# A change to a kernel

A Trainium2 kernel in raw Bass. Each change is traced through the code before it is run; then its result is given, and at the end why.

## The inputs

From the reference program:

~~~python
D_MODEL = 1024
BATCH = 1
SEQ = 256
DEPTH = 2
N_A_LAYERS = max(1, DEPTH // 2)
N_B_LAYERS = DEPTH - N_A_LAYERS
D_RNN = 1536
N_RNN_BLOCKS = 16
RNN_BLOCK = D_RNN // N_RNN_BLOCKS
CONV_WIDTH = 4
RGLRU_C = 8.0
D_FF = -(-8 * D_MODEL // (3 * 256)) * 256
N_HEADS = 16
N_KV_GROUPS = 4
HEADS_PER_GROUP = N_HEADS // N_KV_GROUPS
D_QK = 96
D_V = 64
ROPE_DIMS = D_QK // 4
ROPE_THETA = 500000.0
CMP_BLOCK = 32
CMP_STRIDE = 16
CMP_HIDDEN = 256
SEL_BLOCK = 64
SEL_TOPK = 8
WINDOW = 512
Q_BLOCK = 128
N_BRANCH = 3
EPS = 1e-6
N_MIXERS = 2
N_A = (DEPTH + 1) // N_MIXERS
N_B = DEPTH // N_MIXERS
S5_WIDTH = D_MODEL
S5_GROUP = 16
S5_GROUPS = S5_WIDTH // S5_GROUP
S5_STATE = 64
S5_CHUNK = 128
S5_DT_MIN = 1e-3
S5_DT_MAX = 1e-1
N_HEADS_2 = 8
HEAD_DIM = D_MODEL // N_HEADS_2
ATTN_WIDTH = N_HEADS_2 * HEAD_DIM
MOBA_BLOCK = 256
MOBA_TOPK = 3
ROT_DIM = HEAD_DIM // 4
D_FF_2 = 2816
MACARON_WEIGHT = 0.5
_drawn_inputs = setup_inputs
def setup_inputs(seed=0):
    out = dict(first_inputs(seed))
    for name, value in second_inputs(seed + 1).items():
        if name != "x":
            out[name + "_2"] = value
    return out
def setup_inputs(seed=0):
    import zlib
    import numpy as np
    out = dict(_drawn_inputs(seed))
    spreads = {}
    factors = {'norm_g': 3.683,
     'a_conv_b': 3.6,
     'a_b_ra': 8.0,
     'a_b_ix': 8.0,
     'kv_norm_g': 8.0,
     'cmp_pos_k': 8.0,
     'cmp_pos_v': 3.093,
     'b_gate_bias': 8.0,
     'ffn_norm_2': 3.506,
     'mix_norm_2': 5.904,
     's5_a_re_2': 8.0,
     's5_b_re_2': 2.892,
     's5_b_im_2': 2.913,
     's5_c_re_2': 2.963,
     's5_c_im_2': 2.906,
     'moba_q_norm_2': 8.0,
     'moba_k_norm_2': 8.0}
    for name, (base, spread) in spreads.items():
        noise = np.random.default_rng([zlib.crc32(name.encode()), seed]).standard_normal(out[name].shape)
        drawn = base * np.exp(spread * noise) if base else spread * noise
        out[name] = __import__('jax').numpy.asarray(drawn.astype(out[name].dtype))
    for name, factor in factors.items():
        out[name] = (out[name] * factor).astype(out[name].dtype)
    return out
~~~

## The kernel

This version passes the check below. Parts that the changes do not touch are left out, as marked.

~~~python
from contextlib import ExitStack
import numpy as np
import concourse.bass as bass
import concourse.mybir as mybir
ALU = mybir.AluOpType
ACT = mybir.ActivationFunctionType
AX = mybir.AxisListType
F32 = mybir.dt.float32
F32R = mybir.dt.float32r
I32 = mybir.dt.int32
P = 128
T = 256
D = 1024
KT = D // P
# ... lines 15 to 19 left out
GT = 3
# ... lines 21 to 42 left out
ST = 32
CH = 64
LC = T // CH
POW = LC + 1
# ... lines 47 to 60 left out
def layer_plan():
    return [
        dict(kind="rglru", gain="norm_00", scale=1.0),
        dict(kind="ffn", gain="norm_01", scale=1.0),
        dict(kind="nsa", gain="kv", scale=1.0),
        dict(kind="ffn", gain="norm_11", scale=1.0),
        dict(kind="final", gain=None, scale=1.0),
        dict(kind="ffn", gain="ffn_00", scale=0.5),
        dict(kind="s5", gain="mix_0", scale=1.0),
        dict(kind="ffn", gain="ffn_01", scale=0.5),
        dict(kind="ffn", gain="ffn_10", scale=0.5),
        dict(kind="moba", gain="mix_1", scale=1.0),
        dict(kind="ffn", gain="ffn_11", scale=0.5),
# ... lines 74 to 82 left out
def number_phases(phases):
    units, at = [], {k: 0 for k in HALF}
    hg = 0
    for n, ph in enumerate(phases):
        ph["u0"] = len(units)
        ph["norm"] = ph["hw"] = n
        ph["hg"] = hg if ph["gain"] else None
        hg += ph["gain"] is not None
        ph["next"] = phases[n + 1]["gain"] if n + 1 < len(phases) else None
        ph["next_hg"] = hg
# ... lines 93 to 97 left out
    ffns, after = [], False
    for ph in phases:
# ... lines 100 to 102 left out
        after = after or ph["kind"] == "nsa"
    ffns[0]["prep"] = ffns[1]["tables"] = True
    return units
def two_blocks(nc, ins, out, phases):
    units = number_phases(phases)
    n_halves = 2 * len(units)
    with ExitStack() as ctx:
        def sem(name):
            return ctx.enter_context(nc.semaphore(name))
# ... lines 112 to 132 left out
        hg_hi = sb("hg_hi", [P, KT, T], F32R)
        hg_lo = sb("hg_lo", [P, KT, T], F32R)
# ... lines 135 to 143 left out
        rstd = sb("rstd", [P, T])
# ... lines 145 to 160 left out
        bank = [nc.alloc_psum_tensor(f"bank{b}", [P, 512], F32) for b in range(8)]
# ... lines 162 to 186 left out
        for ph in phases:
# ... lines 188 to 245 left out
        na.at = max(na.at, early.at)
# ... lines 247 to 333 left out
        for ph in phases:
# ... lines 335 to 339 left out
        class Attention:
# ... lines 341 to 352 left out
            def step(self, n):
# ... lines 354 to 359 left out
            def o_tile(self, group, b):
                tiles = slice(2 * group, 2 * group + 2) if self.nsa else slice(4 * group, 4 * group + 4)
                return tiles, slice(P * b, P * b + P)
# ... lines 363 to 368 left out
        for ph in phases:
# ... lines 370 to 374 left out
        s5_ident = s5_par[:, 3 * ST + CH:3 * ST + CH + P]
        s5_skip = s5_par[:, 3 * ST + CH + P:3 * ST + CH + 2 * P]
# ... lines 377 to 384 left out
        bp_s = [prep.sb(f"bp{i}", [P, 2, 4, LC, 32]) for i in range(2)]
# ... lines 386 to 394 left out
        u_s = s5.sb("u_s", [P, KT, T])
        over_u4 = s5.at
        u4_s = s5.sb("u4_s", [P, KT, 4, CH])
# ... lines 398 to 402 left out
        glu = s5_late.sb("glu", [P, 2, KT, T], F32R)
        out_hi, out_lo = glu[:, 0], glu[:, 1]
        sig_s = s5_late.sb("sig_s", [P, 2, 2, T])
        s5_par_in = sem("s5_par_in")
        turn_made = sem("turn_made")
        lam_made = sem("lam_made")
        powers_made = sem("powers_made")
        pool_step = sem("pool_step")
        cb_in = [sem(f"cb_in{i}") for i in range(2)]
        cp_made = sem("cp_made")
        bp_made = sem("bp_made")
        prep_done = sem("prep_done")
        ba_kept = sem("ba_kept")
        k_made = sem("k_made")
        ba_spilled = [sem(f"ba_spilled{i}") for i in range(2)]
        ca_spilled = [sem(f"ca_spilled{i}") for i in range(2)]
        k_spilled = [sem(f"k_spilled{i}") for i in range(2)]
        turns_pool = sem("turns_pool")
        abs_made = sem("abs_made")
        table_made = sem("table_made")
        ba_in = [sem(f"ba_in{i}") for i in range(3)]
        ca_in = [sem(f"ca_in{i}") for i in range(4)]
# ... lines 425 to 435 stand in the diff
        gated = sem("gated")
        outhi_made = sem("outhi_made")
        outlo_made = sem("outlo_made")
        ba_dram = nc.dram_tensor("s5_ba", (KT, P, 2 * 4 * P), F32, kind="Internal").ap()
        ca_dram = nc.dram_tensor("s5_ca", (KT, P, 2 * 4 * P), F32, kind="Internal").ap()
        k_dram = nc.dram_tensor("s5_kernel", (KT * P, P), F32, kind="Internal").ap()
        def z_banks(r):
            return (bank[0], bank[1]) if r % 2 == 0 else (bank[2], bank[3])
        def y_bank(r):
            return bank[(7, 4)[r % 2]]
        def by_chunk(x):
            return x.rearrange("p k (c s) -> p k c s", s=LC)
        block = ctx.enter_context(nc.Block())
        @block.sync
        def _(sp):
            def load(unit, it=0, row_step=0):
                kind, row = units[unit]
                size = 2 * HALF[kind]
                if unit >= RAW:
                    sp.wait_ge(lo_made, 2 * (unit - RAW) + 2 + 2 * row_step * it)
                src = ins[kind]
                if row_step:
                    src = src[bass.ds(row + row_step * it, 1)].rearrange("a p n -> p (a n)")
                else:
                    src = src[row]
# ... lines 461 to 483 left out
        def _(pool):
# ... lines 485 to 593 left out
            def s5_weights(ph):
# ... lines 595 to 605 left out
                for kt in range(KT):
                    i = kt % 2
                    tiles = slice(4 * kt, 4 * kt + 4)
# ... lines 609 to 621 left out
                    shape = [P, 4, LC - 1, 32]
                    b_re, b_im = (bp_s[i][:, part, :, 0:1, :].broadcast_to(shape) for part in range(2))
                    w_re, w_im = (w[:, tiles, :, None].broadcast_to(shape) for w in (lp_re, lp_im))
                    out_re, out_im = bp_s[i][:, 0, :, 1:LC, :], bp_s[i][:, 1, :, 1:LC, :]
                    tmp = prep_tmp[:, :, 0:LC - 1, :]
# ... lines 627 to 635 left out
            def load_m(r):
                k_rows = k_dram.rearrange("(a c) n -> c a n", c=32)
                for row in range(LC):
                    pool.dma_start(m_slot[r % 2][32 * row:32 * row + 32, :, 32 * (LC - 1 - row):P],
                                   k_rows[:, 8 * r:8 * r + 8, 0:32 * (row + 1)]).then_inc(m_in[r % 2], 16)
# ... lines 641 to 703 left out
        def _(act):
            act.dma_start(vec[:, :], ins["vec"]).then_inc(consts_in, 16)
            act.dma_start(h[:, :, :], ins["x"]).then_inc(x_in, 16)
            def split_hi(half, it=0):
# ... lines 708 to 714 left out
                act.activation(w_hi[s][:, 0:n], raw[r][:, c * n:(c + 1) * n], ACT.Copy).then_inc(hi_made, 1)
            def make_hg_hi(gain_name, m):
                act.activation(hg_hi[:, m, :], h[:, m, :], ACT.Copy, scale=gain(gain_name, m)).then_inc(hghi_made, 1)
# ... lines 718 to 738 left out
            def ffn_phase(ph):
                half0 = 2 * ph["u0"]
                pairs0 = PAIRS * ph["f"]
                def pair(p, it=0):
# ... lines 743 to 752 left out
                    act.activation(hid_hi[:, bass.ds(p * 2 * T + 4 * T * it, 2 * T)] if p else hid_hi[:, 0:2 * T],
                                   hid_f[:, :], ACT.Copy).then_inc(hidhi_made, 1)
# ... lines 755 to 767 left out
            def keep_weights(kt):
# ... lines 769 to 775 left out
                for part in range(2):
                    act.activation(ba_sb[i][:, part, :, :], bank[5 + part][:, :].rearrange("p (q n) -> p q n", q=4), ACT.Copy)\
# ... lines 778 to 782 left out
            def rglru_phase(ph):
                half0 = 2 * ph["u0"]
                def gates(g):
# ... lines 786 to 799 left out
                    if g == 0:
                        act.activation(minus_sp8[:, :], sp4[:, :], ACT.Copy, scale=-2.0).then_inc(rexp_made, 1)
                        act.wait_ge(rexp_made, 1)
                    for q in range(GT):
                        act.activation(rec_s[:, GT * g + q, :], r[:, q, :], ACT.Exp,
                                       scale=minus_sp8[:, GT * g + q:GT * g + q + 1]).then_inc(rexp_made, 1)
                    act.wait_ge(rexp_made, GT * g + GT + 1)
                    for q in range(GT):
                        act.activation(r[:, q, :], r[:, q, :], ACT.Tanh,
                                       scale=sp4[:, GT * g + q:GT * g + q + 1]).then_inc(tanh_made, 1)
                    act.wait_ge(tanh_made, GT * g + GT)
                    act.activation(rt[:, :, :], r[:, :, :], ACT.Sqrt).then_inc(rroot_made, 1)
                def hi_of_rec(g):
# ... lines 813 to 815 left out
                    act.activation(rec_hi[:, GT * g:GT * g + GT, :], rec_f(g), ACT.Copy).then_inc(rechi_made, 1)
                for j in range(2 * RT):
# ... lines 818 to 820 left out
                    if j > RT and j % 2:
# ... lines 822 to 824 left out
                        act.activation(y, y, ACT.Gelu_apprx_tanh).then_inc(y_made, 1)
# ... lines 826 to 833 left out
            def attention(att, after_first=None):
                def exps(n):
                    job, branch, group, b, keys = att.step(n)
# ... lines 837 to 841 left out
                def keep(n):
                    job, branch, group, b, keys = att.step(n)
# ... lines 844 to 847 left out
                    for kt in range(b + 1):
                        act.activation(att.prob_t[n % 2][:, kt, :, :], bank[5 + kt][:, :].rearrange("p (i q) -> p i q", i=4),
                                       ACT.Copy).then_inc(prob_kept, 1)
                def hi_of_o(job):
# ... lines 852 to 855 left out
                    act.activation(att.o_hi[:, tiles, tokens], bank[(7, 4)[job % 2]][:, 0:width].rearrange("p (a q) -> p a q", q=P),
                                   ACT.Copy).then_inc(ohi_made, 1)
# ... lines 858 to 867 left out
            def nsa_phase(ph):
                half0 = 2 * ph["u0"]
                base = proj_n["nsa"]
                def hi_of_blocks(dst, src, made):
                    act.wait_ge(blk_made, made)
                    act.activation(dst[:, :, :], src[:, :, :], ACT.Copy).then_inc(blkhi_made, 1)
                for j in range(52):
# ... lines 875 to 878 left out
                    if 2 <= j < 10:
                        act.activation(hq_hi[:, j - 2, :], h[:, j - 2, :], ACT.Copy, scale=gain("norm_10", j - 2)).then_inc(hqhi_made, 1)
# ... lines 881 to 884 left out
                    if j == 33:
                        for side in range(2):
                            act.wait_ge(half_used, half0 + 26 + 8 * side)
                            act.activation(hid_t[:, side, :], bank[side][0:NG * NC, 0:T], ACT.Gelu_apprx_tanh).then_inc(cmp_gelu, 1)
                    if j == 44:
                        s5_lambda()
                    if j >= 34 and j < 50 and j % 2:
                        u = (j - 34) // 2
                        act.wait_ge(proj_read, base + 11 + u + 1)
                        act.activation(qr_s[0:96, 2 * u:2 * u + 2, :], q_s[0:96, 2 * u:2 * u + 2, :], ACT.Copy).then_inc(q_copied, 1)
# ... lines 895 to 898 left out
                def compressed_probs():
                    for b in range(2):
                        act.wait_ge(pc_turned, b + 1)
                        act.activation(prob_c[:, b, :, :], bank[5 + b][:, :].rearrange("p (g q) -> p g q", g=NG), ACT.Copy).then_inc(pc_kept, 1)
                attention(Attention("nsa"), compressed_probs)
                project(ph, half0 + 52, 1)
            def moba_phase(ph):
                half0 = 2 * ph["u0"]
                for j in range(24):
# ... lines 908 to 911 left out
                    if j < 16 and j % 2:
# ... lines 913 to 916 left out
                        act.activation(qk_sq[u % 2][:, :, :], qk_f[u % 2][:, :, :], ACT.Square).then_inc(qksq_made, 1)
                        act.activation(qk_s[:, 2 * u:2 * u + 2, :], qk_f[u % 2][:, :, :], ACT.Copy,
                                       scale=gain("q_gain" if u < 4 else "k_gain", 0)).then_inc(q_copied, 1)
                    if j == 17:
                        act.wait_ge(qkms_made, 8)
                        act.activation(qk_rms[:, :, :], bank[5][:, 0:32].rearrange("p (b n) -> p b n", b=2), ACT.Sqrt,
                                       bias=eps[:, :], scale=float(D // P)).then_inc(qkrms_made, 1)
                attention(Attention("moba"))
                project(ph, half0 + 24, 1)
            def s5_lambda():
                act.wait_ge(turn_made, 1)
                act.wait_ge(pool_const, 3)
                act.activation(s5_lim[:, :], s5_turn[:, :], ACT.Sin, scale=TWO_PI).then_inc(lam_made, 1)
                act.activation(s5_lre[:, :], s5_tmp[:, :], ACT.Sin, scale=-TWO_PI, bias=half_pi[:, :]).then_inc(lam_made, 1)
            def s5_table():
                act.wait_ge(turns_pool, 1)
                act.activation(cos_t[:, :, :], sin_t[:, :, :], ACT.Abs).then_inc(abs_made, 1)
                act.wait_ge(abs_made, 1)
                act.activation(sin_t[:, :, :], sin_t[:, :, :], ACT.Sin, scale=TWO_PI).then_inc(table_made, 1)
                act.activation(cos_t[:, :, :], cos_t[:, :, :], ACT.Sin, scale=-TWO_PI, bias=half_pi[:, :]).then_inc(table_made, 1)
                act.activation(decay[:, :, 1:CH], mag4[:, :, None].broadcast_to([P, ST, CH - 1]), ACT.Copy).then_inc(table_made, 1)
            def s5_phase(ph):
                half0 = 2 * ph["u0"]
# ... lines 940 to 969 stand in the diff
                for mp in range(4):
                    split(12 + mp, 13 + mp)
                    act.wait_ge(half_used, half0 + 13 + mp)
                    if mp >= 2:
                        act.wait_ge(gated, mp - 1)
                    for mm in range(2):
                        act.activation(sig_s[:, mp % 2, mm, :], bank[GLU_BANKS[2 * mp + mm]][:, 0:T], ACT.Sigmoid).then_inc(glu_sig, 1)
                    act.wait_ge(gated, mp + 1)
                    act.activation(out_hi[:, 2 * mp:2 * mp + 2, :], u_s[:, 2 * mp:2 * mp + 2, :], ACT.Copy).then_inc(outhi_made, 1)
                project(ph, half0 + 16, 1)
            act.wait_ge(x_in, 16)
            act.wait_ge(consts_in, 16)
            for m in range(KT):
                make_hg_hi(phases[0]["gain"], m)
                if m == 0:
                    split_hi(0)
            for half in range(1, SPLIT):
                split_hi(half)
            for ph in phases:
                if ph["kind"] == "ffn":
                    ffn_phase(ph)
                elif ph["kind"] == "final":
# ... lines 992 to 1004 left out
        def _(dve):
# ... lines 1006 to 1013 left out
            def make_hg_lo(gain_name, hg, m):
                dve.wait_ge(hghi_made, KT * hg + m + 1)
                dve.scalar_tensor_tensor(hg_lo[:, m, :], h[:, m, :], gain(gain_name, m),
                                         hg_hi[:, m, :].bitcast(F32), ALU.mult, ALU.subtract).then_inc(hg_made, 1)
            def invert(norm):
                dve.wait_ge(rms_made, norm + 1)
                dve.reciprocal(rstd[:, :], rms[:, :]).then_inc(rstd_made, 1)
                dve.wait_ge(rstd_made, norm + 1)
            halves_added = [0]
            def twice(row):
                return row[:, None, :].broadcast_to([P, 2, T])
            def two(x):
                return x.rearrange("p (a t) -> p a t", a=2)
            def add_to_h(ph, m, psum):
                dve.scalar_tensor_tensor(h[:, m, :], psum[:, T:2 * T], ph["scale"], h[:, m, :], ALU.mult, ALU.add).then_inc(h_half, 1)
                halves_added[0] += 1
                dve.wait_ge(h_half, halves_added[0])
                dve.scalar_tensor_tensor(h[:, m, :], psum[:, 0:T], ph["scale"], h[:, m, :], ALU.mult, ALU.add)\
# ... lines 1032 to 1044 left out
            def keep_kernel(kt):
# ... lines 1046 to 1049 left out
                dve.scalar_tensor_tensor(k_sb[i][:, :], s5_skip, gain("s5_d", kt), bank[7][:, 0:P], ALU.mult, ALU.add).then_inc(k_made, 1)
            def ffn_phase(ph):
                half0 = 2 * ph["u0"]
                pairs0 = PAIRS * ph["f"]
                def pair(p, it=0):
# ... lines 1055 to 1061 left out
                    dve.tensor_tensor(two(gate_s[:, :]), two(gate[:, :]), twice(rstd), ALU.mult).then_inc(gate_scaled, 1)
# ... lines 1063 to 1065 left out
                    dve.tensor_tensor(two(up_s[:, :]), two(up[:, :]), twice(rstd), ALU.mult).then_inc(up_scaled, 1)
# ... lines 1067 to 1071 left out
                    at = bass.ds(p * 2 * T + 4 * T * it, 2 * T) if p else slice(0, 2 * T)
# ... lines 1073 to 1126 left out
            def rglru_phase(ph):
# ... lines 1128 to 1166 left out
                for j in range(2 * RT):
# ... lines 1168 to 1170 left out
                    if j < RT and j % 2:
# ... lines 1172 to 1177 left out
                        dve.tensor_tensor(xb[:, m % (2 * GT):m % (2 * GT) + 2, 4:4 + T], two(bank[m // 2 % 4][:, :]), twice(rstd),
                                          ALU.mult).then_inc(xb_made, 1)
                    if j > RT and j % 2:
                        u = (j - RT) // 2
                        dve.wait_ge(half_used, half0 + j + 1)
                        dve.tensor_tensor(y_gelu[:, 2 * u:2 * u + 2, :], two(bank[j // 2 % 4][:, :]), twice(rstd), ALU.mult)\
# ... lines 1184 to 1206 left out
            def attention(att, after_first=None):
                def mask(n):
                    job, branch, group, b, keys = att.step(n)
# ... lines 1210 to 1231 left out
                def factor(n):
                    job, branch, group, b, keys = att.step(n)
# ... lines 1234 to 1264 left out
            def nsa_phase(ph):
                half0 = 2 * ph["u0"]
                base = proj_n["nsa"]
                def blocks(dst, src, rows, col, groups, pos):
                    windows = src[rows].rearrange("p g (n j) -> p g n j", j=CS)
                    n_rows = rows.stop - rows.start
                    for part in range(2):
                        dve.tensor_tensor(
                            dst[rows, CS * part:CS * part + CS, col:col + groups * NC].rearrange("p j (g n) -> p j g n", g=groups),
                            windows[:, :, part:part + NC, :].rearrange("p g n j -> p j g n"),
                            pos[rows, CS * part:CS * part + CS][:, :, None, None].broadcast_to([n_rows, CS, groups, NC]), ALU.add)\
# ... lines 1276 to 1282 left out
                for j in range(52):
# ... lines 1284 to 1291 left out
                    if j < 14 and j % 2:
                        u = j // 2
                        rows = P if u == 2 else 96
                        dve.wait_ge(half_used, half0 + j + 1)
                        dve.tensor_tensor(targets[u], two(bank[u % 4][0:rows, :]), rstd[0:rows, None, :].broadcast_to([rows, 2, T]),
# ... lines 1297 to 1304 left out
                    if j == 7:
                        dve.wait_ge(tabs_in, 32)
                        dve.wait_ge(proj_read, base + 3)
                        blocks(blk_k, kc_raw, slice(0, P), 0, NG, na_small[:, 0:CB])
                    if j == 11:
                        dve.wait_ge(blklo_made, 1)
                        own(dve.memset(blk_v[:, :, :], 0.0))
                        for e in range(2):
                            blocks(blk_v, vc_raw, slice(64 * e, 64 * e + 64), 2 * NC * e, 2, na_small[:, CB:2 * CB])
# ... lines 1314 to 1329 left out
                    if j == 38:
# ... lines 1331 to 1334 left out
                        for i in range(4):
                            rows = slice(32 * i, 32 * i + 32)
                            dve.tensor_copy(vc_s[rows, :, i, :], bank[6][rows, 0:NG * 64].rearrange("p (g v) -> p g v", g=NG))\
                               .then_inc(cmp_kept, 1)
                    if j >= 34 and j < 50 and j % 2:
                        u = (j - 34) // 2
                        dve.wait_ge(half_used, half0 + j + 1)
                        dve.scalar_tensor_tensor(q_s[0:96, 2 * u:2 * u + 2, :], two(bank[u % 4][0:96, :]), 96.0 ** -0.5,
                                                 rstd[0:96, None, :].broadcast_to([96, 2, T]), ALU.mult, ALU.mult).then_inc(proj_read, 1)
# ... lines 1344 to 1350 left out
                dve.tensor_tensor(gate_f[:, :], bank[4][0:48, 0:T], rstd[0:48, :], ALU.mult).then_inc(logits_scaled, 1)
# ... lines 1352 to 1377 left out
            def moba_phase(ph):
                half0 = 2 * ph["u0"]
                for j in range(24):
# ... lines 1381 to 1384 left out
                    if j < 16 and j % 2:
# ... lines 1386 to 1389 left out
                        dve.tensor_tensor(qk_f[u % 2][:, :, :], two(bank[u % 4][:, :]), twice(rstd), ALU.mult).then_inc(qkf_made, 1)
# ... lines 1391 to 1401 left out
                for u in range(4):
# ... lines 1403 to 1405 left out
                    dve.tensor_tensor(k, k, two(bank[u][:, :]), ALU.mult).then_inc(k_scaled, 1)
# ... lines 1407 to 1452 left out
                         dve.tensor_scalar(pc_in[:, :, 0], s5_kim[:, :], -1.0, None, ALU.mult),
                         dve.tensor_tensor(mag4[:, :], s5_mag[:, :], s5_mag[:, :], ALU.mult)])
                several([dve.tensor_tensor(mag4[:, :], mag4[:, :], mag4[:, :], ALU.mult)])
                for n in range(2):
                    several([dve.tensor_tensor(lp_re[:, :, n + 1], lp_re[:, :, n], re, ALU.mult),
                             dve.tensor_tensor(t0, lp_im[:, :, n], im, ALU.mult),
                             dve.tensor_tensor(lp_im[:, :, n + 1], lp_re[:, :, n], im, ALU.mult),
                             dve.tensor_tensor(t1, lp_im[:, :, n], re, ALU.mult)])
                    several([dve.tensor_tensor(lp_re[:, :, n + 1], lp_re[:, :, n + 1], t0, ALU.subtract),
                             dve.tensor_tensor(lp_im[:, :, n + 1], lp_im[:, :, n + 1], t1, ALU.add)])
                for n in range(POW - 1):
                    several([dve.tensor_tensor(pc_re[:, :, n + 1], pc_re[:, :, n], re, ALU.mult),
                             dve.tensor_tensor(t0, pc_in[:, :, n], im, ALU.mult),
                             dve.tensor_tensor(pc_in[:, :, n + 1], pc_in[:, :, n], re, ALU.mult),
                             dve.tensor_tensor(t1, pc_re[:, :, n], im, ALU.mult)])
                    several([dve.tensor_tensor(pc_re[:, :, n + 1], pc_re[:, :, n + 1], t0, ALU.add),
                             dve.tensor_tensor(pc_in[:, :, n + 1], pc_in[:, :, n + 1], t1, ALU.subtract)])
                dve.tensor_copy(t0, mag4[:, :]).then_inc(powers_made, 1)
            def s5_phase(ph):
                half0 = 2 * ph["u0"]
                def split(a, b):
                    for j in range(a, b):
# ... lines 1475 to 1489 stand in the diff
                    z_re, z_im = (b[:, :].rearrange("p (a c) -> p a c", a=8) for b in z_banks(r))
                    h_re, h_im = h_s[r % 2][:, 0], h_s[r % 2][:, 1]
                    def flat(x):
                        return x.rearrange("p a c -> p (a c)")
                    if r == 0:
                        dve.wait_ge(table_made, 3)
                    dve.wait_ge(ba_used, 2 * r + 2)
                    dve.tensor_tensor(t[0], z_re, cos, ALU.mult).then_inc(z_read, 1)
                    dve.tensor_tensor(t[1], z_im, sin, ALU.mult).then_inc(z_read, 1)
                    dve.tensor_tensor(t[2], z_re, sin, ALU.mult).then_inc(z_read, 1)
                    dve.tensor_tensor(t[3], z_im, cos, ALU.mult).then_inc(z_read, 1)
                    dve.wait_ge(z_read, 4 * r + 4)
                    several([dve.tensor_tensor(t[0], t[0], t[1], ALU.add),
# ... lines 1503 to 1508 stand in the diff
                    several([dve.tensor_tensor(t[0], t[0], sin, ALU.mult),
                             dve.tensor_tensor(t[3], t[3], cos, ALU.mult)])
                    if r >= 2:
                        dve.wait_ge(ca_used, 2 * r - 2)
                    dve.tensor_tensor(h_re, t[1], t[2], ALU.subtract).then_inc(h_made, 1)
                    dve.tensor_tensor(h_im, t[0], t[3], ALU.add).then_inc(h_made, 1)
# ... lines 1515 to 1537 stand in the diff
                split(11, 12)
                for mp in range(4):
                    dve.wait_ge(glu_sig, 2 * mp + 2)
                    uu = u_s[:, 2 * mp:2 * mp + 2, :]
                    dve.tensor_tensor(uu, uu, sig_s[:, mp % 2, :, :], ALU.mult).then_inc(gated, 1)
                    split(12 + mp, 13 + mp)
                    dve.wait_ge(outhi_made, mp + 1)
                    dve.tensor_tensor(out_lo[:, 2 * mp:2 * mp + 2, :], uu, out_hi[:, 2 * mp:2 * mp + 2, :].bitcast(F32), ALU.subtract)\
                       .then_inc(outlo_made, 1)
                project(ph, half0 + 16, 1)
            dve.wait_ge(x_in, 16)
            dve.wait_ge(consts_in, 16)
            for m in range(KT):
                make_hg_lo(phases[0]["gain"], 0, m)
                if m == 0:
                    split_lo(0)
            for half in range(1, SPLIT):
                split_lo(half)
            if phase_of("rglru"):
                softplus_lambda()
            for ph in phases:
                if ph["kind"] == "ffn":
                    ffn_phase(ph)
                elif ph["kind"] == "final":
                    invert(ph["norm"])
                    for m in range(KT):
                        dve.scalar_tensor_tensor(h[:, m, :], h[:, m, :], gain("final", m), rstd[:, :],
# ... lines 1565 to 1578 left out
        def _(pe):
# ... lines 1580 to 1594 left out
            def from_hg(half, psum, it=0, hg=None, cols=P):
                hi, lo = weights(half, it)
                for k in range(KT):
                    if hg is not None:
                        pe.wait_ge(hg_made, KT * hg + k + 1)
                    last = three_passes(psum, hi[:, k * cols:(k + 1) * cols], lo[:, k * cols:(k + 1) * cols],
                                        hg_hi[:, k, :], hg_lo[:, k, :], k == 0, k == KT - 1)
                last.then_inc(half_used, 1)
# ... lines 1603 to 1616 left out
            def ffn_phase(ph):
                half0 = 2 * ph["u0"]
                pairs0 = PAIRS * ph["f"]
                def pair(p, it=0):
                    half = half0 + 4 * p
                    for side in range(2):
# ... lines 1623 to 1626 left out
                        for c in range(2):
                            from_hg(half + 2 * side + c, psum[:, c * T:(c + 1) * T], it,
                                    hg=ph["hg"] if p == 0 and side == 0 and c == 0 else None)
# ... lines 1630 to 1667 left out
            def chunk_weights(kt):
# ... lines 1669 to 1674 left out
                for part in range(2):
                    for q in range(4):
                        pe.transpose(bank[5 + part][:, P * q:P * q + P], b[:, part, q, :, :].rearrange("p s n -> p (s n)"), s5_ident)
                for part in range(2):
                    for q in range(4):
                        last = pe.matmul(bank[7][32 * q:32 * q + 32, 0:P], b[:, part, q, 0, :],
                                         c[:, part, q, 0:LC, :].rearrange("p s n -> p (s n)"), start=part == 0, stop=part == 1)
                last.then_inc(prep_done, 1)
            def rglru_phase(ph):
# ... lines 1684 to 1700 left out
                for j in range(2 * RT):
# ... lines 1702 to 1707 left out
                    from_hg(half0 + j, bank[u % 4][:, j % 2 * T:(j % 2 + 1) * T], hg=ph["hg"] if j == 0 else None)
# ... lines 1709 to 1723 left out
            def token_major(half, side, psum):
                hi, lo = weights(half)
                for b in range(2):
                    t = slice(P * b, P * b + P)
                    for q in range(KT // 2):
                        k = side * (KT // 2) + q
                        w = slice(q * T, (q + 1) * T)
                        out_ap = psum[b][:, 0:T]
                        pe.matmul(out_ap, hg_hi[:, k, t], hi[:, w], start=k == 0, stop=False)
                        pe.matmul(out_ap, hg_lo[:, k, t], hi[:, w], start=False, stop=False)
                        last = pe.matmul(out_ap, hg_hi[:, k, t], lo[:, w], start=False, stop=k == KT - 1)
                last.then_inc(half_used, 1)
            def attention(att, score, pv, step_waits, after_first):
                def scores(n):
                    job, branch, group, b, keys = att.step(n)
# ... lines 1739 to 1745 left out
                def turn(n):
                    job, branch, group, b, keys = att.step(n)
# ... lines 1748 to 1763 left out
                def kept_at(att, n):
                    return kept0[0] + sum(att.step(x)[3] + 1 for x in range(n))
# ... lines 1766 to 1779 left out
            def nsa_phase(ph):
                half0 = 2 * ph["u0"]
                base = proj_n["nsa"]
                for j in range(18):
# ... lines 1784 to 1786 left out
                    if j in (4, 5):
                        from_hg(half0 + j, bank[u % 4][:, j % 2 * T:(j % 2 + 1) * T])
                    elif j < 14:
                        from_hg(half0 + j, bank[u % 4][0:96, j % 2 * T:(j % 2 + 1) * T], hg=ph["hg"] if j == 0 else None, cols=96)
# ... lines 1791 to 1794 left out
                for j in range(18, 26):
# ... lines 1796 to 1799 left out
                    for q in range(4):
                        tok = 4 * (j - 18) + q
                        w = slice(T * q, T * q + T)
# ... lines 1803 to 1805 left out
                for j in range(26, 34):
# ... lines 1807 to 1809 left out
                    for q in range(4):
                        tok = 4 * (j - 26) + q
                        w = slice(T * q, T * q + T)
# ... lines 1813 to 1878 left out
                def step_waits(n):
                    group = att.step(n)[2]
# ... lines 1881 to 1891 left out
            def moba_phase(ph):
# ... lines 1893 to 1900 left out
                for j in range(16):
# ... lines 1902 to 1904 left out
                    from_hg(half0 + j, bank[u % 4][:, j % 2 * T:(j % 2 + 1) * T], hg=ph["hg"] if j == 0 else None)
# ... lines 1906 to 1918 left out
                att = Attention("moba")
                pe.wait_ge(tabs_in, 16 * (2 * ("nsa" in sub_n) + 1))
                pe.wait_ge(qkrstd_made, 1)
                pe.wait_ge(proj_read, proj_n["moba"] + 8)
                for u in range(4):
                    for c in range(2):
                        for b in range(2):
                            r = qk_rstd[:, b, 8 + 2 * u + c:9 + 2 * u + c].broadcast_to([P, P])
                            last = pe.matmul(bank[u][:, T * c + P * b:T * c + P * b + P], r, att.ident, start=True, stop=True)
                    last.then_inc(krs_made, 1)
                def score(branch, hd, b):
                    return qk_s[:, hd, P * b:P * b + P], qk_s[:, 8 + hd, :]
                def pv(psum, group, b, i):
                    hd = 4 * group + i
                    job = 2 * group + b
                    for kt in range(b + 1):
                        last = pe.matmul(psum[:, P * i:P * i + P], v_s[:, kt, P * hd:P * hd + P], att.prob_t[job % 2][:, kt, i, :],
                                         start=kt == 0, stop=kt == b)
                    return last
                attention(att, score, pv, lambda n: pe.wait_ge(k_scaled, 4), None)
                project(ph, half0 + 24, 1, 8, mo_o,
                        lambda k: pe.wait_ge(o_made, job_n["moba"] + 2 * (k // 4) + 2))
# ... lines 1941 to 1947 stand in the diff
                        pe.wait_ge(ba_in[kt % 3], 16 * (kt // 3 + 1))
                        for q in range(4):
                            at = slice(CH * (4 * (kt % 2) + q), CH * (4 * (kt % 2) + q) + CH)
                            for part in range(2):
# ... lines 1952 to 1962 stand in the diff
                            a = 4 * (kt % 2) + q
                            pe.matmul(y_bank(r)[:, CH * a:CH * a + CH], m_slot[r % 2][:, a, :], u4_s[:, kt, q, :], start=True, stop=False)
                            for part in range(2):
                                last = pe.matmul(y_bank(r)[:, CH * a + 1:CH * a + CH], ca_slot[kt % 4][:, part, q, :],
                                                 h_s[r % 2][:, part, a, 0:CH - 1], start=False, stop=part == 1)
                        last.then_inc(ca_used, 1)
                def gate_products(i, columns):
                    side, mp = divmod(i, 4)
                    hi, lo = weights(half0 + 8 + i)
                    for mm in columns:
                        m = 2 * mp + mm
                        if side == 0 and mm == columns[0]:
# ... lines 1975 to 1981 stand in the diff
                                pe.wait_ge(glo_made, k // 2 + 1)
                            w = slice((2 * kk + mm) * P, (2 * kk + mm + 1) * P)
                            last = three_passes(bank[GLU_BANKS[m]][:, 0:T], hi[:, w], lo[:, w], hg_hi[:, k, :], hg_lo[:, k, :],
# ... lines 1985 to 2011 stand in the diff
                pe.wait_ge(glu_sig, 8)
                project(ph, half0 + 16, 1, 8, glu,
                        lambda k: pe.wait_ge(outlo_made, k // 2 + 1))
            for ph in phases:
                if ph["kind"] == "ffn":
                    ffn_phase(ph)
                elif ph["kind"] == "final":
                    mean_square(ph["norm"])
                elif ph["kind"] == "rglru":
                    rglru_phase(ph)
                elif ph["kind"] == "nsa":
                    nsa_phase(ph)
                elif ph["kind"] == "moba":
                    moba_phase(ph)
                elif ph["kind"] == "s5":
                    s5_phase(ph)
def units_8(w):
    n = w.shape[1]
    return w.reshape(KT, P, n // 256, 2, P).transpose(2, 1, 3, 0, 4).reshape(n // 256, P, 2 * KT * P)
def units_k(w):
    kt = w.shape[0] // P
    return w.reshape(kt, P, D // P, P).transpose(2, 1, 0, 3).reshape(D // P, P, kt * P)
# ... lines 2034 to 2047 left out
    tiles = []
# ... lines 2049 to 2055 left out
    return np.stack(tiles, axis=1)
def rotary_table(rows, half):
# ... lines 2058 to 2060 left out
    out = np.zeros((rows, 2 * T), np.float32)
# ... lines 2062 to 2075 left out
def rows_padded(a, rows=P):
    return np.concatenate([a, np.zeros((rows - a.shape[0],) + a.shape[1:], a.dtype)])
# ... lines 2078 to 2083 left out
def lay_out(i):
    gk, gv = NG * 96, NG * 64
    kv = i["kv_w"]
    k_cmp, v_cmp, k_sel, v_sel, k_win, v_win = np.split(kv, np.cumsum([gk, gv, gk, gv, gk]), axis=1)
# ... lines 2088 to 2137 left out
    starts = LC * np.arange(CH, dtype=np.float32)
# ... lines 2139 to 2158 left out
~~~

## The check

Each version is built for the chip and then run in the instruction-level simulator with its race detector on. The run must end, and the outputs must be finite and agree with the reference within bounds. A version can fail by a data race, a semaphore race, a deadlock, NaN or inf, wrong values, a read of memory that it has not written, or a refusal by the build. The simulator fills memory that was never written with NaN and refuses most reads of bytes that still belong to an earlier tile.

## Change 1, to the kernel above

~~~diff
--- before.py
+++ after.py
@@ -425,11 +425,15 @@
         m_in = [sem(f"m_in{i}") for i in range(2)]
         ba_used = sem("ba_used")
         ca_used = sem("ca_used")
+        u_made = sem("u_made")
         u4_made = sem("u4_made")
         z_read = sem("z_read")
         z_scanned = sem("z_scanned")
         h_made = sem("h_made")
+        u4_turned = sem("u4_turned")
         g_made = sem("g_made")
+        g_turned = sem("g_turned")
+        g_kept = sem("g_kept")
         ghi_made = sem("ghi_made")
         glo_made = sem("glo_made")
         glu_sig = sem("glu_sig")
@@ -940,30 +944,41 @@
                 def split(a, b):
                     for j in range(a, b):
                         split_hi(half0 + j + SPLIT)
+                def keep_chunk_rows(r):
+                    act.wait_ge(u4_turned, r + 1)
+                    act.activation(u4_s[:, 2 * r:2 * r + 2, :, :], y_bank(r)[:, :].rearrange("p (k q c) -> p k q c", k=2, q=4), ACT.Copy)\
+                       .then_inc(u4_made, 1)
                 def gelu(r):
                     act.wait_ge(ca_used, 2 * r + 2)
-                    y = y_bank(r)[:, :].rearrange("p (k q c) -> p k q c", k=2, q=4)
-                    for q in range(4):
-                        for step in range(LC):
-                            act.activation(by_chunk(u_s[32 * q:32 * q + 32, 2 * r:2 * r + 2, :])[:, :, :, step],
-                                           y[32 * step:32 * step + 32, :, q, :], ACT.Gelu_apprx_tanh).then_inc(g_made, 1)
+                    act.activation(u4_s[:, 2 * r:2 * r + 2, :, :], y_bank(r)[:, :].rearrange("p (k q c) -> p k q c", k=2, q=4),
+                                   ACT.Gelu_apprx_tanh).then_inc(g_made, 1)
                 def hi_of_g(r):
                     if r == 0:
                         act.wait_ge(half_used, half0 + 8)
-                    act.wait_ge(g_made, 16 * (r + 1))
-                    act.activation(hg_hi[:, 2 * r:2 * r + 2, :], u_s[:, 2 * r:2 * r + 2, :], ACT.Copy).then_inc(ghi_made, 1)
+                    act.wait_ge(g_turned, r + 1)
+                    g = two(y_bank(r)[:, :])
+                    act.activation(hg_hi[:, 2 * r:2 * r + 2, :], g, ACT.Copy).then_inc(ghi_made, 1)
+                    act.activation(u_s[:, 2 * r:2 * r + 2, :], g, ACT.Copy).then_inc(g_kept, 1)
+                def two(x):
+                    return x.rearrange("p (a t) -> p a t", a=2)
                 split(0, 2)
                 root(ph["norm"])
-                split(2, 4)
-                split(4, 6)
-                split(6, 8)
+                split(2, 3)
+                keep_chunk_rows(0)
+                split(3, 5)
+                keep_chunk_rows(1)
+                split(5, 7)
+                keep_chunk_rows(2)
+                split(7, 8)
                 gelu(0)
+                keep_chunk_rows(3)
                 hi_of_g(0)
                 gelu(1)
                 hi_of_g(1)
                 gelu(2)
+                split(8, 9)
                 hi_of_g(2)
-                split(8, 11)
+                split(9, 11)
                 gelu(3)
                 hi_of_g(3)
                 split(11, 12)
@@ -1475,15 +1490,8 @@
                         split_lo(half0 + j + SPLIT)
                 def keep_u(r):
                     dve.wait_ge(half_used, half0 + 2 * r + 2)
-                    u = by_chunk(two(bank[5 + r % 2][:, :]))
-                    scale = by_chunk(twice(rstd))
-                    for q in range(4):
-                        rows = slice(32 * q, 32 * q + 32)
-                        for step in range(LC):
-                            row = LC - 1 - step
-                            dve.tensor_tensor(u4_s[32 * row:32 * row + 32, 2 * r:2 * r + 2, q, :], u[rows, :, :, step],
-                                              scale[rows, :, :, step], ALU.mult).then_inc(u4_made, 1)
-                def states(r):
+                    dve.tensor_tensor(u_s[:, 2 * r:2 * r + 2, :], two(bank[5 + r % 2][:, :]), twice(rstd), ALU.mult).then_inc(u_made, 1)
+                def states(r, between=None):
                     tiles = slice(8 * r, 8 * r + 8)
                     cos, sin, keep = cos_t[:, tiles, :], sin_t[:, tiles, :], decay[:, tiles, :]
                     t = [x[:, :, :] for x in rot]
@@ -1503,6 +1511,8 @@
                              dve.tensor_tensor(t[3], t[3], t[2], ALU.subtract)])
                     dve.tensor_tensor_scan(flat(t[0]), flat(keep), flat(t[0]), 0.0, ALU.mult, ALU.add).then_inc(z_scanned, 1)
                     dve.tensor_tensor_scan(flat(t[3]), flat(keep), flat(t[3]), 0.0, ALU.mult, ALU.add).then_inc(z_scanned, 1)
+                    if between:
+                        between()
                     dve.wait_ge(z_scanned, 2 * r + 2)
                     several([dve.tensor_tensor(t[1], t[0], cos, ALU.mult),
                              dve.tensor_tensor(t[2], t[3], sin, ALU.mult)])
@@ -1515,23 +1525,22 @@
                     dve.wait_ge(h_made, 2 * r + 2)
                 def lo_of_g(r):
                     dve.wait_ge(ghi_made, r + 1)
-                    dve.tensor_tensor(hg_lo[:, 2 * r:2 * r + 2, :], u_s[:, 2 * r:2 * r + 2, :], hg_hi[:, 2 * r:2 * r + 2, :].bitcast(F32),
+                    dve.tensor_tensor(hg_lo[:, 2 * r:2 * r + 2, :], two(y_bank(r)[:, :]), hg_hi[:, 2 * r:2 * r + 2, :].bitcast(F32),
                                       ALU.subtract).then_inc(glo_made, 1)
                 split(0, 2)
                 invert(ph["norm"])
                 keep_u(0)
-                split(2, 4)
+                split(2, 3)
                 keep_u(1)
+                split(3, 4)
                 states(0)
-                split(4, 6)
                 keep_u(2)
                 states(1)
-                split(6, 8)
                 keep_u(3)
                 states(2)
                 lo_of_g(0)
-                lo_of_g(1)
-                states(3)
+                split(4, 8)
+                states(3, lambda: lo_of_g(1))
                 lo_of_g(2)
                 split(8, 11)
                 lo_of_g(3)
@@ -1941,7 +1950,7 @@
             def s5_phase(ph):
                 half0 = 2 * ph["u0"]
                 def chunk_inputs(r):
-                    pe.wait_ge(u4_made, 16 * (r + 1))
+                    pe.wait_ge(u4_made, r + 1)
                     if r >= 2:
                         pe.wait_ge(z_read, 4 * (r - 1))
                     for kt in (2 * r, 2 * r + 1):
@@ -1952,11 +1961,35 @@
                                 last = pe.matmul(z_banks(r)[part][:, at], ba_slot[kt % 3][:, part, q, :], u4_s[:, kt, q, :],
                                                  start=True, stop=True)
                         last.then_inc(ba_used, 1)
+                def unit_rows(q):
+                    return s5_skip[32 * q:32 * q + 32, 0:32]
+                def turn_inputs(r):
+                    pe.wait_ge(u_made, r + 1)
+                    if r >= 2:
+                        pe.wait_ge(u4_made, r - 1)
+                    out = y_bank(r)[:, :].rearrange("p (k q c) -> p k q c", k=2, q=4)
+                    for step in range(LC):
+                        row = LC - 1 - step
+                        for q in range(4):
+                            last = pe.matmul(out[32 * row:32 * row + 32, :, q, :], unit_rows(q),
+                                             by_chunk(u_s[32 * q:32 * q + 32, 2 * r:2 * r + 2, :])[:, :, :, step], start=True, stop=True)
+                    last.then_inc(u4_turned, 1)
+                def turn_outputs(r):
+                    pe.wait_ge(g_made, r + 1)
+                    out = y_bank(r)[:, :].rearrange("p (k c s) -> p k c s", k=2, s=LC)
+                    for q in range(4):
+                        for step in range(LC):
+                            last = pe.matmul(out[32 * q:32 * q + 32, :, :, step], unit_rows(step),
+                                             u4_s[32 * step:32 * step + 32, 2 * r:2 * r + 2, q, :], start=True, stop=True)
+                    last.then_inc(g_turned, 1)
                 def chunk_outputs(r):
                     pe.wait_ge(m_in[r % 2], 16 * LC * (r // 2 + 1))
                     pe.wait_ge(h_made, 2 * r + 2)
                     if r >= 2:
-                        pe.wait_ge(g_made, 16 * (r - 1))
+                        pe.wait_ge(g_kept, r - 1)
+                        pe.wait_ge(glo_made, r - 1)
+                    else:
+                        pe.wait_ge(u4_made, r + 3)
                     for kt in (2 * r, 2 * r + 1):
                         pe.wait_ge(ca_in[kt % 4], 16 * (kt // 4 + 1))
                         for q in range(4):
@@ -1975,7 +2008,8 @@
                             if mp < 3:
                                 pe.wait_ge(z_read, 12 if mp == 0 else 16)
                             else:
-                                pe.wait_ge(g_made, 48 if m == 6 else 64)
+                                pe.wait_ge(g_kept, 3 if m == 6 else 4)
+                                pe.wait_ge(glo_made, 3 if m == 6 else 4)
                         for kk in range(4):
                             k = 4 * side + kk
                             if mp == 0 and mm == 0 and kk % 2 == 0:
@@ -1985,27 +2019,39 @@
                                                 k == 0, k == KT - 1)
                     if columns[-1] == 1:
                         last.then_inc(half_used, 1)
-                def u_unit(u):
-                    for c in range(2):
-                        if c == 0 and u >= 2:
-                            pe.wait_ge(u4_made, 16 * (u - 1))
-                        from_hg(half0 + 2 * u + c, bank[5 + u % 2][:, c * T:(c + 1) * T], hg=ph["hg"] if u == 0 and c == 0 else None)
-                u_unit(0)
+                def u_half(u, c):
+                    if c == 0 and u >= 2:
+                        pe.wait_ge(u_made, u - 1)
+                    from_hg(half0 + 2 * u + c, bank[5 + u % 2][:, c * T:(c + 1) * T], hg=ph["hg"] if u == 0 and c == 0 else None)
+                u_half(0, 0)
+                u_half(0, 1)
                 mean_square(ph["norm"])
-                u_unit(1)
+                u_half(1, 0)
+                turn_inputs(0)
+                u_half(1, 1)
                 chunk_inputs(0)
-                u_unit(2)
+                u_half(2, 0)
+                turn_inputs(1)
+                u_half(2, 1)
                 chunk_inputs(1)
-                u_unit(3)
+                u_half(3, 0)
+                turn_inputs(2)
+                u_half(3, 1)
                 chunk_outputs(0)
                 chunk_inputs(2)
+                turn_inputs(3)
+                turn_outputs(0)
                 chunk_outputs(1)
                 chunk_inputs(3)
+                turn_outputs(1)
                 chunk_outputs(2)
-                for i in range(3):
-                    gate_products(i, (0, 1))
+                gate_products(0, (0, 1))
+                turn_outputs(2)
+                gate_products(1, (0, 1))
+                gate_products(2, (0, 1))
                 gate_products(3, (0,))
                 chunk_outputs(3)
+                turn_outputs(3)
                 gate_products(3, (1,))
                 for i in range(4, 8):
                     gate_products(i, (0, 1))
~~~

### Trace

1. Hunks in diff order.
 - Semaphores: `u_made`, `u4_turned`, `g_turned`, `g_kept` are added.
 - ScalarE: `keep_chunk_rows` copies y_bank (7, 4, 7, 4) into `u4_s`. `gelu` becomes one op from y_bank to `u4_s`. `hi_of_g` reads the turned bank twice, into `hg_hi` and `u_s`. The splits are reordered.
 - VectorE: `keep_u` writes `u_s`. `states` gains `between`. `lo_of_g` reads y_bank. `split(4, 8)` moves later.
 - TensorE: `chunk_inputs` waits on new counts. `turn_inputs` and `turn_outputs` are new. The `chunk_outputs` and `gate_products` waits change, and halves are interleaved with turns.

2. Index mapping. The old `keep_u` put `u[rows of q, :, :, step]` at `u4_s[32*row...]` with `row = LC - 1 - step`. `turn_inputs` writes `out[32 * row:32 * row + 32, :, q, :]` from `u_s` rows of q at that step: the same map. The old gelu sent `y[32*step..., :, q, :]` to rows of q at `step`, as `turn_outputs` does. Each rhs is [32, 2, 64] and each output [32, 2, 64]. The two views of the bank are 2·4·64 = 512 and 2·64·4 = 512.

3. Is `unit_rows(q)` an identity? `keep_kernel` adds `s5_skip` times gain d to the kernel. `load_m` places `k_rows[..., 0:32*(row+1)]` starting at column 32·(3−row), which for row = 3−step is output block `step`. Lag 0 is therefore columns 0:32, and the skip term there must be a 32-wide identity in each 32-row group. lhsT and rhs share start partition 32q (or 32·step). The Trainium skill's TensorE page allows starts 0/32/64/96 for row and column tiles. Both operands are F32, as in the existing `ba_slot` by `u4_s` product. The fill and placement of `s5_par` are in omitted lines; it was written for `keep_kernel` before this phase.

4. Bank 7, even r. `turn_inputs(0)` waits u_made≥1, which follows `invert`, so the mean square has been read whichever bank it used. Keep(0) reads it (u4_made 1). `turn_inputs(2)` waits u4_made≥1. Keep(2) gives u4_made 3. `chunk_outputs(0)` waits `u4_made, r + 3` = 3. gelu(0) waits ca_used 2, and `turn_outputs(0)` waits g_made 1. Readers give g_kept 1 and glo_made 1, and `chunk_outputs(2)` waits for both. `gate_products` at m=6 waits 3 and 3. Bank 4 follows likewise: `chunk_outputs(1)` waits u4_made 4, `chunk_outputs(3)` waits 2 and 2, m=7 waits 4 and 4. Writers and readers close at whole-bank level.

5. Does anything order the second ScalarE read and the VectorE read? `hi_of_g` increments ghi_made on its first copy, then issues the `u_s` copy from the same bank. `lo_of_g` waits only ghi_made, so both may read bank 7 at once. The Trainium skill's PSUM page says ScalarE-read with VectorE-read on one bank and quadrant raises a collision on the chip. Nothing orders them. No bytes are written by either, so values and byte-level ordering hold; this matters only if the simulator polices read-read bank use, which no text settles.

6. TensorE row tiles. In `turn_inputs` the four q use row tiles 0, 32, 64, 96 into one bank and quadrant (32·row). The Trainium skill's PSUM page warns that different row tiles may not write one bank at once. `turn_outputs` does this over `step` too. The byte ranges are disjoint and matmuls start and finish in program order. Each product has start=True and stop=True, and clearing bits leaves data. The values are right in an in-order model; the chip hazard stays open.

7. `u_s` and `u4_s` reuse. VectorE writes u_s(r), and TensorE reads it before u4_turned. ScalarE rewrites it after g_turned, later on TensorE. Gating reads `u_s` after glu_sig, which descends from half_used, behind `g_kept` 4 at m=7. gelu overwrites `u4_s` after ca_used 2r+2, the last reader; `turn_outputs` reads after g_made. If `glu` overlays `u4_s` (`over_u4` hints at it), out_hi is written after half_used half0+13, past `turn_outputs(3)` on TensorE. Earlier overlays under `u_s`: keep_u(0) waits for half0+2, after this phase's first two halves were used, so earlier projections are finished.

8. Deadlock, start. ScalarE: `split(2,3)` needs about half 2 used (`u_half(1,0)`); keep(0) needs `turn_inputs(0)`, next on TensorE. `split(3,5)` needs halves 3 and 4: `chunk_inputs(0)` needs u4_made 1, and `u_half(2,0)` needs u_made 1. Keep(1) needs u_made 2, and keep_u(1) comes after half 3. `split(5,7)`: `chunk_inputs(1)` needs u4_made 2, then `u_half(3,0)` needs u_made 2. `turn_inputs(2)` needs u_made 3, from keep_u(2) after states(0), whose ba_used 2 is met. It runs on.

9. Middle. `chunk_outputs(0)` needs h_made 2, then `chunk_inputs(2)` z_read 4. `turn_inputs(3)` needs u_made 4, from keep_u(3) after states(1), whose ba_used 4 is met. gelu(0) precedes keep(3); gelu needs only ca_used 2. `turn_outputs(0)` has g_made 1, `chunk_outputs(1)` u4_made 4, `chunk_inputs(3)` z_read 8, `turn_outputs(1)` g_made 2. `chunk_outputs(2)` has h_made 6, g_kept 1, glo_made 1.

10. Tail. `lo_of_g(1)` inside states(3) needs ghi_made 2, from `turn_outputs(1)`, which does not need states(3). It touches no `rot` tile. `gate_products(0)` needs glo_made 2. `turn_outputs(2)` needs g_made 3, and gelu(2) precedes `split(8,9)`. That split waits about half 8, already past. `lo_of_g(2)` feeds m=6. `chunk_outputs(3)` has h_made 8; then `turn_outputs(3)`, g_made 4, g_kept 4.

11. Does late `split(4, 8)` starve the weights? VectorE reaches keep_u(3) having split lows to half0+3+SPLIT, while half 7 must be used. That needs SPLIT≥4. ScalarE's `split(7,8)` needs a raw slot whose unit's lows are made, which comes to RAW≥2. Both constants are in omitted lines. Nothing printed contradicts them, and half 8's low, at SPLIT 4, comes from `split(4, 8)` before its `lo_of_g(1)` wait.

12. Forecast. The counts close, no wait cycle shows, and the mapping equals the old one. The main risks are the unordered ScalarE/VectorE reads of one bank (step 5) and the row tiles (step 6), then the unseen SPLIT. The riskiest new access that closes is `chunk_outputs(0)` overwriting bank 7, closed by `pe.wait_ge(u4_made, r + 3)`. A pass is the likelier outcome, with a bank conflict the leading alternative.

Verdict before the run: it passes the check (chance of passing: 62 in 100).

### Result

The version failed with a data race.

~~~text
PsumBankConflict: PSUM bank conflict (core 0): PE WRITE(bank7) and the earlier PE WRITE(bank7) both use PSUM bank 7, partitions 96-127, and nothing orders them: the earlier instruction is PE instruction #6762 and engine PE is only synchronized with PE instructions through #6737. PSUM collision: two Tensor Engine matmuls from different row tiles (stationary operands at SBUF partitions 0 and 32, tiling mode 32x32) write the same PSUM bank quadrant (partitions 96-127 and 96-127) without ordering. The PE array runs different row tiles of one tiling mode concurrently; on trn2 this is NRT error 1004 (PSUM_COLLISION) at 4 or more fp32 columns per matmul and silently wrong sums at 1-2 columns.
Prior Instruction I-12756 :  PE Matmult wait:S[u_made]>=1 out=[dt.float32@bank7_set+49152:[[512, 32], [256, 2], [1, 64]]] in=[dt.float32@u_s_182_set:[[2048, 32], [4, 128]], dt.float32@s5_par_150_set+288:[[416, 32], [1, 32]]] start_tensor_calc=True stop_tensor_calc=True tile_size=(32, 32) tile_position=(0, 96) 
Current Instruction I-12757 :  PE Matmult out=[dt.float32@bank7_set+49216:[[512, 32], [256, 2], [1, 64]]] in=[dt.float32@u_s_182_set+65536:[[2048, 32], [4, 128]], dt.float32@s5_par_150_set+13600:[[416, 32], [1, 32]]] start_tensor_calc=True stop_tensor_calc=True tile_size=(32, 32) tile_position=(32, 96) 
~~~

## Trying a fix

Step 6 found it: in `turn_inputs(0)`, `step` 0, the products for `q` 0 and 1 are tiles (0, 96) and (32, 96) into bank 7, partitions 96-127. `turn_outputs` repeats it. One 128-row tile is needed; step 5's unordered bank reads also need a wait.

~~~diff
--- before.py
+++ after.py
@@ -1526,4 +1526,5 @@
                 def lo_of_g(r):
                     dve.wait_ge(ghi_made, r + 1)
+                    dve.wait_ge(g_kept, r + 1)
                     dve.tensor_tensor(hg_lo[:, 2 * r:2 * r + 2, :], two(y_bank(r)[:, :]), hg_hi[:, 2 * r:2 * r + 2, :].bitcast(F32),
                                       ALU.subtract).then_inc(glo_made, 1)
@@ -1963,5 +1964,5 @@
                         last.then_inc(ba_used, 1)
                 def unit_rows(q):
-                    return s5_skip[32 * q:32 * q + 32, 0:32]
+                    return s5_ident[:, 32 * q:32 * q + 32]
                 def turn_inputs(r):
                     pe.wait_ge(u_made, r + 1)
@@ -1973,5 +1974,5 @@
                         for q in range(4):
                             last = pe.matmul(out[32 * row:32 * row + 32, :, q, :], unit_rows(q),
-                                             by_chunk(u_s[32 * q:32 * q + 32, 2 * r:2 * r + 2, :])[:, :, :, step], start=True, stop=True)
+                                             by_chunk(u_s[:, 2 * r:2 * r + 2, :])[:, :, :, step], start=True, stop=True)
                     last.then_inc(u4_turned, 1)
                 def turn_outputs(r):
@@ -1981,5 +1982,5 @@
                         for step in range(LC):
                             last = pe.matmul(out[32 * q:32 * q + 32, :, :, step], unit_rows(step),
-                                             u4_s[32 * step:32 * step + 32, 2 * r:2 * r + 2, q, :], start=True, stop=True)
+                                             u4_s[:, 2 * r:2 * r + 2, q, :], start=True, stop=True)
                     last.then_inc(g_turned, 1)
                 def chunk_outputs(r):
~~~

Columns of `s5_ident` select the same 32 rows from all 128 partitions, so every turn uses row tile 0, as `chunk_weights` already does with 32-column outputs. The `g_kept` wait puts VectorE's bank read after both ScalarE copies and adds no cycle, because that copy directly follows the counted one. The rows multiplied by zero are all written. The unseen `SPLIT`, `RAW` and overlays remain the risk; a pass is likely. Chance of passing: 83 in 100.

The patched version passed the check.

The run confirms the row-tile cure: each turn product now spans all 128 rows, and nothing was run on a chip. That gives up row tiles running side by side. The `g_kept` wait orders the two bank reads, giving up their overlap; no run tested it alone. The forecast's "32-column outputs" is false: `chunk_weights` has 32 stationary columns, so 32 output partitions, each 128 columns wide. Its "One 128-row tile is needed" is too strong: a wait between products of different row tiles that write one bank would also order them. The fill of `s5_ident` is in left-out lines; its use as the identity of `pe.transpose` in `chunk_weights` and the passing run support it.

## Why change 1 failed

The rule that decides the case is in the Trainium skill's PSUM page: two TensorE writes from different row tiles of one tiling mode may not go into one bank and 32-partition quadrant at once, and software must order them. Before the change, ScalarE and VectorE moved these rows themselves, and the products printed for these banks in the phase took operands over all 128 partitions.

A chip would be harmed: each turn matmul writes 2 × 64 = 128 fp32 columns, and the same page gives error 1004 from 4 columns up.

The trace in hindsight. Step 6 reached the exact place and left it open only as a chip hazard. After citing the warning it argued that "matmuls start and finish in program order" and that the values hold in an in-order model. That assumed queue order separates row tiles; the PSUM page records collisions between such writes. `unit_rows(q)` inside `for q in range(4)` showed this one before any run.

Step 4's "close at whole-bank level" overlooked writer against writer within one turn. Step 3 checked that the start partitions were legal, not what concurrent row tiles do.

Step 5's suspicion was sound and left too soft. `ghi_made` let `lo_of_g` read `two(y_bank(r)[:, :])` while ScalarE's second copy could read the same bank, which the PSUM page calls a collision (not run alone). Its claim that values hold because neither side writes is false on a chip: the same page says colliding readers mostly get wrong data. In the patched version `lo_of_g` also waits for `g_kept`, so its read follows both copies.

To carry over. When a change adds matmuls whose operands start at different 32-partition rows, check whether any two from different row tiles of one tiling mode write the same PSUM bank and quadrant with no wait that orders them; program order and disjoint columns do not make that safe.
